# Two-layer hybrid transformer: softmax attention, retention heads and gated feed-forward network

A Trainium2 kernel in Tile, and a series of changes to it. Each change is traced through the code, then its result is given.

The kernel keeps the residual stream in eight `h` tiles of 128 features and runs `DEPTH` = 2 layers, each with four attention groups, four retention heads and a feed-forward part. The projection and feed-forward products are split into high and low F32R parts and done as three TensorE matmuls each, into PSUM tiles from `psum` (two slots of two banks) or `psum_a` (four single banks). Weights are loaded into `raw` buffers and converted job by job into single-slot tiles such as `whi0` and `whi1`, while attention and retention steps are woven between the projection steps. The feed-forward part works in six `ROUNDS`, some of which use `Pair` and `Unit` objects that park partial sums and join them later. Tracked dependencies on tiles and slots order the engines, and `pin` additionally keeps chosen instructions in program order.

## The inputs

The reference program's inputs, by name, type and shape:

~~~text
x: float32 [1, 512, 1024]
meta_tokens: float32 [16, 1024]
attn_norm: float32 [2, 1024]
w_in: float32 [2, 1024, 3592]
b_fgate: float32 [2, 8]
ret_gn: float32 [2, 512]
w_out: float32 [2, 1024, 1024]
ffn_norm: float32 [2, 1024]
w_gate: float32 [2, 1024, 2816]
w_up: float32 [2, 1024, 2816]
w_down: float32 [2, 2816, 1024]
final_norm: float32 [1024]
~~~

## The kernel

This version passes the check below. Parts that the changes do not touch are left out, as marked.

~~~python
import math
from contextlib import ExitStack
import numpy as np
import concourse.bass as bass
import concourse.tile as tile
from concourse import mybir
from concourse._compat import with_exitstack
F32 = mybir.dt.float32
F32R = mybir.dt.float32r
AF = mybir.ActivationFunctionType
ALU = mybir.AluOpType
D = 1024
NK = D // 128
SEQ = 512
META = 16
T = SEQ + META
DEPTH = 2
FH = 8
FP = FH // 2
RH = 4
DFF = 2816
NF = DFF // 128
ROUNDS = ((0, 2), (2, 6), (6, 10), (10, 14), (14, 18), (18, 22))
PLAIN = 2
SEVENTHS = (1, 2, 3, 4)
SEVEN = (0, 1, 2, 3)
HB = NK // 2
EPS = 1e-6
NBLK = SEQ // 128
TP = 128 * (NBLK + 1)
GAMMA = tuple(1.0 - 2.0 ** (-5 - h) for h in range(RH))
NEG = -1.0e30
HALF = T // 2
PSTEP = 416
UP = 1
LEAD = 14
@with_exitstack
def hybrid_kernel(ctx, tc, x_t, w_in, w_fl, w_out, w_gate, w_up, w_down, vecs, b_fg, rope, decay, mask, ident, out_t):
    nc = tc.nc
    const = ctx.enter_context(tc.tile_pool(name="const", bufs=1))
    state = ctx.enter_context(tc.tile_pool(name="state", bufs=1))
    wp = ctx.enter_context(tc.tile_pool(name="wp", bufs=2))
    tmp = ctx.enter_context(tc.tile_pool(name="tmp", bufs=2))
    h = [state.tile([128, T], F32, name=f"h{k}") for k in range(NK)]
    idt = const.tile([128, 128], F32, name="idt")
    msk = const.tile([128, T], F32, name="msk")
    pick = const.tile([32 + FH, FH], F32, name="pick")
    vec = const.tile([128, vecs.shape[1]], F32, name="vec")
    nc.scalar.dma_start(vec, vecs)
    bfg = const.tile([FH, DEPTH], F32, name="bfg")
    ones = const.tile([128, 128], F32R, name="ones")
    nc.vector.memset(ones.bitcast(F32), 1.0)
    wide = tmp.tile([128, T], F32R, name="wide", tag="sg", bufs=1)[:, 0:512]
    nc.vector.memset(wide.bitcast(F32), 1.0)
    epsc = const.tile([128, 1], F32, name="epsc")
    nc.vector.memset(epsc, EPS)
    onec = const.tile([128, 1], F32, name="onec")
    nc.vector.memset(onec, 1.0)
    nc.gpsimd.memset(msk[:, 0:T - 128], 0.0)
    p_tiles, t_tiles, pm_tiles, v_tiles, end_tiles, q_tiles, k_tiles, f_tiles = [], [], [], [], [], [], [], []
    rot = {"pm": 0, "": 0}
    phase = {}
    def enter(name, side="left"):
        if side in phase:
            old, cm = phase.pop(side)
            cm.__exit__(None, None, None)
            phase.pop(old)
        if name:
            cm = tc.tile_pool(name=name, bufs=1, side=side, reuse_waits="tile")
            phase[side] = name, cm
            phase[name] = cm.__enter__()
    def enter_att(l):
        enter("att")
        enter("fox", "right")
        q_tiles[:] = [phase["fox"].tile([128, T], F32R, name=f"qo{s}") for s in range(2)]
        k_tiles[:] = [phase["fox"].tile([128, T], F32R, name=f"kc{s}") for s in range(2)]
        f_tiles[:] = [phase["fox"].tile([32 + FH, T], F32R, name="fs")]
        for s in range(2):
            rest = slice(64 * (1 - s), 64 * (2 - s))
            zero(l, k_tiles[s][rest].bitcast(F32))
            nc.gpsimd.memset(q_tiles[s][rest].bitcast(F32), 1.0)
        zero(l, f_tiles[0].bitcast(F32))
        p_tiles[:] = [phase["fox"].tile([128, PSTEP * NBLK + 128], F32, name="pr")]
        zero(l, ends(p_tiles[0])[96:128, :, META:2 * META])
        v_tiles[:] = [phase["fox"].tile([128, TP], F32, name=f"pd{i}") for i in range(2)]
        for t in v_tiles:
            zero(l, t[:, T:TP])
        t_tiles[:] = [phase["fox"].tile([128, NBLK + 1, T], F32R, name=f"pt{i}") for i in "hl"]
        for t in t_tiles:
            nc.gpsimd.memset(corners(t).bitcast(F32), 0.0)
        if l == 0:
            nc.gpsimd.memset(t_tiles[0][:, 4, 0:META].bitcast(F32), 0.0)
        pm_tiles[:] = [phase["att"].tile([32, 32], F32, name=f"pm{i}") for i in range(2)] if l == 0 else []
        for t in pm_tiles:
            zero(l, t)
        end_tiles[:] = [phase["att"].tile([128, META], F32R, name=f"re{i}") for i in range(2)]
        for t in end_tiles:
            zero(l, t.bitcast(F32))
    def ends(t):
        return t.rearrange("p (n c) -> p n c", c=2 * META)[:, 4::(PSTEP + 128) // (2 * META)]
    def corners(t):
        return t.rearrange("p j c -> p (j c)").rearrange("p (n c) -> p n c", c=META)[:, ::(T + 128) // META]
    def repeat(vt, c0, n, at):
        nc.scalar.copy(vt[:, at:at + 32 * n].rearrange("p (n c) -> p n c", c=32)[:, :, 0:META],
                       vt[:, c0:c0 + META].unsqueeze(1).broadcast_to([128, n, META]))
    def zero(l, t):
        nc.gpsimd.memset(t, 0.0)
    def take(lst, key):
# ... lines 109 to 111 left out
    def sv(t, real, p0=0, p1=128):
        if real:
            return t[p0:p1, META:T]
        return t[p0:p1, 0:T].rearrange("p (a b) -> p a b", a=2)
    def pv(ps, real, p0=0, p1=128):
        if real:
            return ps[p0:p1, 0, 0:SEQ]
        return ps[p0:p1, :, 0:HALF]
    def pieces(real):
# ... lines 121 to 125 left out
    def split(hi, lo, src, pinned=False):
        return [pin(f, pinned).ins for f in (nc.scalar.copy(hi, src), nc.vector.tensor_sub(lo, src, hi.bitcast(F32)))]
    jobs = []
    later = set()
    def fetch(j):
        job = jobs[j]
        if "load" in job:
            job["load"]()
        elif "raw" not in job:
            n = job["src"].shape[1]
            job["raw"] = wp.tile([128, NK, 128], F32, name="raw", tag="raw", bufs=4)
            if j > 1:
                nc.sync.dma_start(job["raw"], job["src"]) if n == NK else \
                    nc.sync.dma_start(job["raw"][:, 0:n], job["src"])
    def slot(i):
        pool, n, size = (phase["ring"], f"f{i - 2}", HB) if i > 1 else (wp, f"{i}", NK)
        return [pool.tile([128, size, 128], F32R, name=p + n, tag=p + n, bufs=1) for p in ("whi", "wlo")]
# ... lines 143 to 145 left out
    def convert(j, upto=NK, pinned=False):
# ... lines 147 to 163 left out
        while job["split"] < min(n, upto):
# ... lines 165 to 176 left out
            job["split"] = c1
    def dense_steps(src, parts, pool=False, banks=False, ahead=(1, 4), own=None, wait=None, far=False, after=None):
        j = len(jobs)
        jobs.append({"src": src, "pool": pool, "own": own, "after": after})
        def chunk(k0, k, n, xs, cols, ps, done):
            def go():
                convert(j)
                if k == 0:
                    t = [psum_a() for _ in cols] if banks else psum()
                    ps.append(t)
                    ps.append(t if banks else [t[:, b] for b in range(2)])
                size = jobs[j]["w"][0][0]
                _, hi, lo = jobs[j]["w"][(k0 + k) // size]
                wk = (k0 + k) % size
                xh, xl = xs(k)
                for i, (w, x) in enumerate(((hi, xh), (hi, xl), (lo, xh))):
                    for b, (c0, c1) in enumerate(cols):
                        nc.tensor.matmul(ps[1][b][:, 0:c1 - c0], w[:, wk, :], x[:, c0:c1],
                                         start=(k == 0 and i == 0), stop=(k == n - 1 and i == 2))
                if k == n - 1:
                    done(ps[0]) if wait is None else wait.append((ps[0], done))
                for half, at_step in enumerate(ahead):
                    if k0 + k == at_step:
                        convert(j + 1, 4 * half + 4)
                        if far:
                            convert(j + 2, 4 * half + 4)
# ... lines 203 to 215 left out
    def spread(steps, a, b):
        d = (b - a) / max(len(steps) - 1, 1)
        return [(a + (i + (0.8 if f in later else 0)) * d, f) for i, f in enumerate(steps)]
    def merge(base, *placed):
        todo = sorted((p for group in placed for p in group), key=lambda p: p[0])
        out = []
        for i, f in enumerate(base):
            while todo and todo[0][0] <= i:
                out.append(todo.pop(0)[1])
            out.append(f)
        return out + [f for _, f in todo]
    def banks(ffn):
# ... lines 228 to 231 left out
        phase["banks"] = cms = [tc.tile_pool(name=n, bufs=k, space=bass.MemoryType.PSUM, reuse_waits="tile") for n, k in (("psd", 2), ("psa", 4))]
# ... lines 233 to 235 left out
    def bank_tile(key, n, i, shape):
# ... lines 237 to 242 left out
        return phase[key].tile([128, *shape], F32, name=tag, tag=tag, bufs=bufs)
    def psum(i=None):
        return bank_tile("psd", 2, i, (2, 512))
    def psum_a(i=None):
        return bank_tile("psa", 4, i, (512,))
    tags = {"tq": ("w", 4), "xsw": ("w", 4), "sq": ("w", 4), "sd": ("w", 4), "ol": ("w", 4), "z": ("w", 4),
            "z2": ("w", 4), "sqh": ("sqh", 1), "sql": ("sql", 1), "ge": ("nwt", 1), "r": ("w", 4),
            "sg": ("sg", 1), "R": ("R", 1), "nwt": ("nwt", 1), "ss": ("nwt", 1)}
    def tt(name, dt=F32):
        tag, bufs = tags[name]
        return tmp.tile([128, T], dt, name=name, tag=tag, bufs=bufs)
    def at(tag, dt=F32R, shape=(128, T), bufs=None):
        return phase["att"].tile(list(shape), dt, name=tag, tag=tag, bufs=bufs)
    def fft(tag, dt=F32R, shape=(128, T), bufs=None):
        return phase["ffn"].tile(list(shape), dt, name=tag, tag=tag, bufs=bufs)
# ... lines 258 to 292 left out
    RSC = -1.0 / (2.0 * D)
    FULL = ((0, HALF), (HALF, T))
    REAL = ((META, T),)
    def pin(f, pinned=True):
        if pinned:
            tc.keep_in_program_order(f)
        return f
    def scale_split(st, gcol, cols, then=None):
        c = slice(cols[0][0], cols[-1][1])
        st["x"] = []
        for k in range(NK):
            xh = state.tile([128, T], F32R, name=f"xh{k}", tag=f"xh{k}")
            xl = state.tile([128, T], F32R, name=f"xl{k}", tag=f"xl{k}")
# ... lines 306 to 312 left out
            if then and k in then:
                then[k]()
    def squares(st, cols, pinned=False, att=True):
        c = slice(cols[0][0], cols[-1][1])
        acc = tt("ss")
# ... lines 318 to 336 left out
    def mix_tile(i):
        return at(f"mxh{i}"), at(f"mxl{i}")
    V_ATTN, V_FFN, V_FIN, V_GN = 0, 2 * NK, 4 * NK, 5 * NK
    ROWS = ((0, 64), (64, 128))
    def load_gates(l, st):
        st["wfr"] = wp.tile([128, NK, FH], F32, name="wfr", tag="wfr", bufs=1)
# ... lines 343 to 383 left out
    LOGS = "natural_log_exp_and_others"
    ROOTS = "abs_reciprocal_sqrt_and_small"
# ... lines 386 to 398 left out
    def fox_dense(l, g, ly, real, st):
        QC = REAL if real else FULL
# ... lines 401 to 450 left out
    def fox_steps(g, st, ly, real):
# ... lines 452 to 454 left out
        def values():
            st["v"] = [at(f"vv{s}", shape=(128, 5, 128)) for s in range(2)]
            for j0, n, p3 in transpose_into(st["vt"], KOFF):
                for s in range(2):
# ... lines 459 to 462 left out
                    nc.vector.tensor_sub(v[:, :, b0:b1], p3[:, :, a0:a1], v[:, :, a0:a1].bitcast(F32))
            st["mt"] = at("mixt", F32)
        def span(b):
            nq = META if b < 0 else 128
            nk = META if b < 0 else META + 128 * (b + 1)
            return nq, nk, (0 if b < 0 else META + 128 * b)
        def scores(s, b):
            nq, nk, q0 = span(b)
            m0 = T - max(nk, 128)
            segs = FULL if nk == T else ((0, nk),)
            pt = take(pm_tiles, "pm") if b < 0 else p_tiles[0][:, PSTEP * b:PSTEP * b + nk]
            mins = []
            normalise()
            for c0, c1 in segs:
                sc = psum_a()
                for i, (qq, kk) in enumerate(zip(st["q"][s], st["k"][s])):
                    nc.tensor.matmul(sc[0:nq, 0:c1 - c0], qq[:, q0:q0 + nq], kk[:, c0:c1],
                                     start=(i == 0), stop=(i == 1))
                nm = tmp.tile([128, 1], F32, name="nmax", tag="nmax", bufs=6)
                with tc.high_priority():
                    nc.vector.tensor_tensor_reduce(pt[0:nq, c0:c1], sc[0:nq, 0:c1 - c0], msk[0:nq, m0 + c0:m0 + c1],
                                                   -1.0, 3.0e38, ALU.add, ALU.min, nm[0:nq])
                mins.append(nm)
            nmax = mins[0]
            if len(mins) > 1:
                nc.vector.tensor_tensor(nmax, mins[0], mins[1], ALU.min)
            if b < 0:
                rsum = tmp.tile([META, 1], F32, name="rsum", tag="rsum", bufs=4)
            else:
                if (s, b) == (0, 0):
                    st["sums"] = tmp.tile([128, NBLK, 2], F32, name="sums", tag="sums")
                rsum = st["sums"][:, b, s:s + 1]
            pr = pt[0:nq, 0:nk]
            nc.scalar.activation(pr, pr, AF.Exp, bias=nmax[0:nq], scale=-1.0, accum_out=rsum)
            info[s, b] = pt
            if b == blocks[-1]:
                st["ends"] = at("pe", F32, (32, NBLK, 32), 2)
                nc.vector.transpose(st["ends"], ends(p_tiles[0])[96:128])
            if b < 0:
                info["open"] = (pr, rsum)
            elif (s, b) == todo[-1]:
                nc.vector.reciprocal(st["sums"], st["sums"])
                st["rows"] = tt("tq")
                nc.scalar.copy(st["rows"][:, 0:SEQ].rearrange("p (b s d) -> p b s d", b=NBLK, s=2),
                               st["sums"].unsqueeze(3).broadcast_to([128, NBLK, 2, 64]))
        def normalise():
            if "open" in info:
                pr, rs = info.pop("open")
                nc.vector.reciprocal(rs, rs)
                nc.vector.tensor_scalar_mul(pr, pr, rs)
        def turn(s, b):
            nq, nk, q0 = span(b)
            pth, ptl = t_tiles
            if (s, b) == todo[-2]:
                normalise()
            if b < 0:
                e = at("pm", F32, (128, 32))[64:96]
                nc.vector.transpose(e, info[s, b])
                nc.scalar.copy(pth[64:64 + META, 4, 0:META], e[0:META, 0:META])
                nc.vector.tensor_sub(pth[96:96 + META, 4, 0:META], e[0:META, 0:META], pth[64:64 + META, 4, 0:META].bitcast(F32))
                return
            for j0, n, p3 in transpose_into(info[s, b], [128 * j for j in range(b + 1)]):
                split(pth[:, j0:j0 + n, q0:q0 + nq], ptl[:, j0:j0 + n, q0:q0 + nq], p3[:, :, 0:nq])
            if b == blocks[-1]:
                e = st["ends"][0:META, :, 32 - META:32]
                nc.scalar.copy(corners(pth)[0:META, 1:], e)
                nc.vector.tensor_sub(corners(ptl)[0:META, 1:4], e[:, 0:3], corners(pth)[0:META, 1:4].bitcast(F32))
                nc.vector.tensor_sub(pth[32:32 + META, 4, SEQ:T], e[:, 3], pth[0:META, 4, SEQ:T].bitcast(F32))
        def product(s):
            mt, v, pt = st["mt"], st["v"][s], t_tiles
            a0, a1 = ROWS[s]
            b0, b1 = ROWS[1 - s]
            ol = tt("ol")
            if not real:
                po = psum_a()
                nc.tensor.matmul(po[:, 0:META], v[:, 4, :], pt[0][:, 4, 0:META], start=True, stop=True)
                with tc.high_priority():
                    nc.scalar.copy(ol[a0:a1, 0:META], po[b0:b1, 0:META])
                    nc.vector.tensor_add(mt[a0:a1, 0:META], po[a0:a1, 0:META], ol[a0:a1, 0:META])
            po = psum_a()
            for j in range(5):
                c0 = max(0, KOFF[j] - META)
                for i, pp in enumerate(pt if j < 4 else pt[:1]):
                    nc.tensor.matmul(po[:, c0:SEQ], v[:, j, :], pp[:, j, META + c0:T],
                                     start=(j == 0 and i == 0), stop=(j == 4))
            with tc.high_priority():
                nc.scalar.copy(ol[a0:a1, META:T], po[b0:b1, :])
                nc.vector.tensor_add(mt[a0:a1, META:T], po[a0:a1, :], ol[a0:a1, META:T])
            if s == 1:
                rb = psum_a()
                for b in range(NBLK):
                    nc.tensor.transpose(rb[:, 128 * b:128 * b + 128], st["rows"][:, 128 * b:128 * b + 128], idt)
                nc.vector.tensor_mul(mt[:, META:T], rb, mt[:, META:T])
                mh, ml = mix_tile(2 * (g % 2))
                split(sv(mh, real), sv(ml, real), sv(mt, real))
                st["mix"] = (mh, ml)
        steps = []
        n = len(todo)
        lag = 3
        for i in range(n + lag):
            if i < n:
                steps.append(lambda a=todo[i]: scores(*a))
# ... lines 565 to 574 left out
    KOFF = (0, 128, 256, 384, SEQ)
    KLEN = (128, 128, 128, 128, META)
    def ret_dense(l, hd, ly, real, st, which, other):
        QC = REAL if real else FULL
        def rope_done(nm, rl):
            def go(ps):
                xsw = tt("xsw")
                nc.scalar.copy(sv(xsw, rl, 0, 64), pv(ps, rl, 64, 128))
                nc.scalar.copy(sv(xsw, rl, 64, 128), pv(ps, rl, 0, 64))
                nc.vector.tensor_mul(sv(xsw, rl), sv(xsw, rl), sv(ly["sr"], rl))
                t1 = tt("tq")
                nc.vector.tensor_mul(sv(t1, rl), pv(ps, rl), sv(ly["cr"], rl))
                nc.vector.tensor_add(sv(t1, rl), sv(t1, rl), sv(xsw, rl))
                th = at(nm + "h")
                tl = at(nm + "l")
                split(sv(th, rl), sv(tl, rl), sv(t1, rl))
                st[nm] = (th, tl)
# ... lines 592 to 597 left out
        def g_done(ps):
            sg = tt("sg")
            nc.vector.scalar_tensor_tensor(sv(sg, real), pv(ps, real), RSC, sv(ly["R"], real), ALU.mult, ALU.mult)
            st["sg"] = sg
            if hd > 1:
                with tc.issue_after(other["rounded"]) if hd == 2 else ExitStack():
                    silu(sv(sg, real), LOGS)
                return
            u, v = sv(tt("ge"), real), sv(at("gr", F32), real)
            x = sv(sg, real)
            nc.vector.tensor_scalar_max(u, x, -80.0)
            nc.scalar.activation(u, u, AF.Exp, scale=-1.0)
            nc.scalar.activation(v, u, AF.Ln, bias=onec)
            nc.scalar.activation(v, v, AF.Exp, scale=-1.0)
            st["open"] = u, v, x
# ... lines 613 to 617 left out
    def ret_steps(l, hd, st, real):
        QC = REAL if real else FULL
        qlo = META if real else 0
        kept = {}
        def values():
            vh = at("rvh", shape=(128, 5, 128))
            vl = at("rvl", shape=(128, 5, 128))
            mean = tmp.tile([128, 5, 1], F32, name="mean", tag="mean")
# ... lines 626 to 727 left out
        def head_norm():
            d = st["d"]
            r = col_rstd(st["parts"], 128, QC, "r", aside=hd == 2 and not real, mark=st)
            gn = tmp.tile([128, 1], F32, name="gn", tag="gn")
# ... lines 732 to 738 left out
        G = ((0,), (1,), (2, 3, 4))
        return [values] + [lambda g=g: scores(g) for g in G] + [lambda g=g: product(g) for g in G] + [weigh, head_norm, gate]
    def add_h(m, real, after=None):
        def go(ps):
            if isinstance(ps, list):
                for t, (c0, c1) in zip(ps, REAL if real else FULL):
                    nc.vector.tensor_add(h[m][:, c0:c1], t[:, 0:c1 - c0], h[m][:, c0:c1])
            else:
                with tc.high_priority():
                    add = nc.vector.tensor_add(sv(h[m], real), pv(ps, real), sv(h[m], real))
                if after is not None:
                    after["added", m] = add.ins
        return go
    def out_proj(l, rnd, mix, real, after=None):
        cols = REAL if real else FULL
        xs = lambda k: mix[k]["mix"]
# ... lines 755 to 760 left out
    def ffn(l, st, real, last):
        QC = REAL if real else FULL
        t0 = META if real else 0
        w = (T - t0) // 2
        HC = ((t0, t0 + w), (t0 + w, T))
# ... lines 766 to 773 left out
        def g_done(f):
            def go(ps):
                sg = tt("sg")
                if isinstance(ps, list):
                    for v, (c0, c1) in zip(ps, QC):
                        nc.vector.scalar_tensor_tensor(sg[:, c0:c1], v[:, 0:c1 - c0], RSC, st["R"][:, c0:c1],
                                                       ALU.mult, ALU.mult)
                else:
                    nc.vector.scalar_tensor_tensor(sv(sg, real), pv(ps, real), RSC, sv(st["R"], real), ALU.mult, ALU.mult)
                silu(sv(sg, real))
                sgs[f] = sg
            return go
        def u_done(f):
            def go(ps):
                u = tt("tq")
                with tc.high_priority() if f == PLAIN - 1 else ExitStack():
                    nc.vector.scalar_tensor_tensor(sv(u, real), pv(ps, real), RSC, sv(st["R"], real), ALU.mult, ALU.mult)
                nc.vector.tensor_mul(sv(u, real), sv(u, real), sv(sgs[f], real))
                fh, fl = act_tile(f)
                split(sv(fh, real), sv(fl, real), sv(u, real))
                acts[f] = (fh, fl)
            return go
        def x_forms(k):
            def go():
                if k == 0:
                    st["t"] = [[fft(f"t{p}{i}", shape=(128, 2, 4, w)) for p in "hl"] for i in range(2)]
                s = fft("S", F32, (128, 4, w), 2)
                sc = two(tt("z"))
                a, b = ((h[k][:, c0:c1], h[HB + k][:, c0:c1]) for c0, c1 in HC)
                g0, g1 = vcol(V_FFN + l * NK + k), vcol(V_FFN + l * NK + HB + k)
                with tc.issue_after(st["scaled"].ins) if real else ExitStack():
                    nc.scalar.activation(sc, two(h[k]), AF.Copy, scale=g0)
                nc.vector.tensor_sub(s[:, 0], sc[:, 1], sc[:, 0])
                for i, t in enumerate((sc[:, 1], s[:, 0])):
                    nc.vector.scalar_tensor_tensor(s[:, 1 + i], b[1], g1, t, ALU.mult, ALU.subtract)
                nc.vector.scalar_tensor_tensor(s[:, 3], a[1], g1, s[:, 2], ALU.mult, ALU.subtract)
                th, tl = (t[:, k % 2] for t in st["t"][k // 2])
                split(th, tl, s)
            return go
# ... lines 813 to 820 left out
        def place_jobs(steps):
# ... lines 822 to 834 left out
            for i, j in enumerate(order):
# ... lines 836 to 850 left out
                free[s] = final[j]
            def both(js, s):
                def go():
                    for j in js:
                        convert(j)
                    s()
# ... lines 857 to 862 left out
            def chunk(k):
                def go():
                    _, hi, lo = jobs[j]["w"][0]
                    xh, xl = x(k)
                    for i, (a, b) in enumerate(((hi, xh), (hi, xl), (lo, xh))):
                        nc.tensor.matmul(bank()[:, 0:b.shape[-1]], a[:, o + k, :], b, start=(fresh and k == 0 and i == 0),
                                         stop=(k == n - 1 and i == 2), skip_group_check=not (fresh and final))
                    if k == n - 1 and done:
                        done()
                go.use = j, 1
                return go
# ... lines 874 to 907 left out
        def form(r, n):
            return lambda k: forms[r, n, k]
        def act_block(f0, row, col):
            return lambda k: [two(t)[:, col] for t in acts[f0 + 2 * row + k]]
        class Pair:
# ... lines 913 to 917 left out
            def load(self):
                if "r" not in self.t:
                    t = self.t["r"] = wp.tile([128, NK, 128], F32, name="raw", tag="raw", bufs=4)
# ... lines 921 to 944 left out
                def go():
                    if n not in self.t:
                        if n in (6, 5):
                            ps = self.t["both"] = psum(self.other())
                            self.t[6], self.t[5] = ps[:, 0], ps[:, 1]
                        else:
                            self.t[n] = psum_a(spare(n in (2, 4)))
                    return self.t[n]
                return go
            def move(self, n, back):
                def go():
                    self.bank(n)()
                    if n in (6, 5):
                        o, v = shared()[:, self.p, 1:3], self.t["both"][:, :, 0:w]
                    else:
                        o, v = self.home(n), self.t[n][:, 0:w]
                    with tc.high_priority():
                        nc.scalar.copy(o, v) if back else nc.scalar.copy(v, o)
# ... lines 963 to 980 left out
        class Unit:
# ... lines 982 to 991 left out
            def load(self):
                if "a" not in self.t:
                    for n, src, pool, tag, bufs in (("a", w_gate, wp, "raw", 4), ("b", w_up, phase["ffn"], "fraw", 2)):
                        self.t[n] = pool.tile([128, NK, 128], F32, name=tag, tag=tag, bufs=bufs)
                        nc.sync.dma_start(self.t[n], src[l, self.f])
            def make1(self, i):
                def go(hi, lo):
                    with tc.issue_after(st["ready"]) if self.f == PLAIN else ExitStack():
                        splits(hi, lo, self.t["a"][:, HB * i:HB * i + HB])
# ... lines 1001 to 1014 left out
                def go(hi, lo):
                    a, b = (self.t[n][:, HB * i:HB * i + HB] for n in "ab")
                    with tc.high_priority(60) if self.f == PLAIN else ExitStack():
                        if i == 0:
                            nc.vector.tensor_sub(b, a, b)
                        splits(hi, lo, b)
# ... lines 1021 to 1026 left out
                def go():
                    if n not in self.t:
                        if "order" not in st:
                            st["order"], st["zy"] = [rot["psa"] + i for i in range(4)], rot["psd"]
                        if n == "x":
                            self.t["x"] = psum_a(st["order"][self.f % 2])
                        else:
                            ps = self.t["zy"] = psum(st["zy"] + self.f)
                            self.t["z"], self.t["y"] = ps[:, 0], ps[:, 1]
                    return self.t[n]
                return go
            def keep(self, i):
                def go():
                    z, y, x = (self.bank(n)()[:, 0:w] for n in "zyx")
                    with tc.high_priority():
                        if i == 0:
                            nc.scalar.copy(z, x)
                        elif i == 1:
                            self.t["e"] = fft("e", F32, (128, 272), 2)[:, 0:w]
                            nc.scalar.copy(self.t["e"], y)
                        elif i == 2:
                            nc.vector.tensor_add(y, x, self.t["e"])
                        else:
                            nc.vector.tensor_add(self.t["e"], x, self.t["e"])
# ... lines 1051 to 1075 left out
            def head(self):
                x, z = (self.bank(n) for n in "xz")
                return (product(self.w1[0], 0, x_block(0, 0), x, True, False, done=self.keep(0)),
                        product(self.w1[1], 0, x_block(1, 0), z, False, True))
            def rows(self):
                x, y = (self.bank(n) for n in "xy")
                return (product(self.w2, HB, t_form(0), y, True, False, done=self.keep(1)),
# ... lines 1083 to 1086 left out
        def down_jobs(p, f0, f1):
            n = f1 - f0
            t = {}
            def load():
                if t:
                    return
                t["r"] = wp.tile([128, NK, 128], F32, name="raw", tag="raw", bufs=4)
# ... lines 1094 to 1100 left out
            if last and n == HB and p == 3:
                t1 = []
                for s, j in enumerate(js):
                    jobs[j]["home"] = lambda s=s: room(t1, s)
            for j in js:
                if n == HB and not last and p:
                    jobs[j]["late"] = (0, 1) if p == 1 else (2, 3, 4)
            return [(j, 0) for j in js]
        def room(t, s):
            if not t:
                t.append(fft("tl1", shape=(128, 2, 4, w)).rearrange("p a b c -> p (a b c)")[:, 0:4 * HB * 128].rearrange("p (i a b) -> p i a b", i=4, a=HB))
            return t[0][:, 2 * s], t[0][:, 2 * s + 1]
        def quarter(j, p, f0, i, col):
            t = {}
            o = two(h[2 * p + i])[:, col]
            def bank():
                if not t:
                    t[0] = psum_a(spare(col))
                return t[0]
            def move(back):
                def go():
                    v = bank()[:, 0:w]
                    with tc.high_priority():
                        nc.scalar.copy(o, v) if back else nc.scalar.copy(v, o)
                return go
            return [move(False)], product(j, 2 * i, lambda k: [two(t)[:, col] for t in acts[f0 + k]], bank, False, True, 2, move(True))
        def apply(p):
            b = two(h[2 * p + 1])
            nc.vector.tensor_sub(b[:, 0], b[:, 0], b[:, 1])
        def down(j, m, f0, f1):
            n = f1 - f0
            ps = []
            banks = m == NK - 1
            def chunk(k):
                def go():
                    if k == 0:
                        ps.append([psum_a() for _ in HC] if banks else psum())
                    cols = QC if real else HC
                    t = ps[0] if banks else [ps[0][:, b] for b in range(2)]
                    _, hi, lo = jobs[j]["w"][0]
                    fh, fl = acts[f0 + k]
                    for i, (a, b) in enumerate(((hi, fh), (hi, fl), (lo, fh))):
                        for v, (c0, c1) in enumerate(cols):
                            nc.tensor.matmul(t[v][:, 0:c1 - c0], a[:, k, :], b[:, c0:c1], start=(k == 0 and i == 0), stop=(k == n - 1 and i == 2))
                    if k == n - 1 and banks:
                        for v, (c0, c1) in zip(t, HC):
                            nc.vector.tensor_add(h[m][:, c0:c1], v[:, 0:c1 - c0], h[m][:, c0:c1])
                    elif k == n - 1:
                        nc.vector.tensor_add(sv(h[m], real), pv(ps[0], real), sv(h[m], real))
                go.use = j, 2
                return go
            return [chunk(k) for k in range(n)]
# ... lines 1153 to 1164 left out
        for r, (f0, f1) in enumerate(ROUNDS):
            for f in range(f0, f1):
# ... lines 1167 to 1181 left out
                u.last()
                y, x2, x3, y2, x4 = u.rows()
                k2 = [u.keep(2)]
                if r - 1 in SEVENTHS:
                    pair = Pair(r - 1, p, lambda f=f: st["zy"] + f + 1)
                    d, b = pair.steps()
                    late = [[lambda r=r, k=k: fourth_form(r, k)] if r in SEVENTHS and f == f1 - 1 else [] for k in range(2)]
                    e = [[g] for g in ends] or [[]] * 7
                    steps += b[1] + b[2] + y + e[0] + b[6] + x2 + e[1] + d[1] + (z + d[2] if f == f0 else d[2] + z) + k2 + e[2] + b[7] + d[6] + d[5] + e[3] + d[7] + b[4] + x3 + e[4] + y2 + e[5] + b[3] + d[4] + late[0] + follow(f) + x4 + e[6] + d[3] + late[1]
                    ends = pair.joins() if r - 1 == SEVENTHS[-1] else []
                    continue
                j = down_jobs(p, g0, g1)[0][0]
# ... lines 1194 to 1198 left out
                steps.append(lambda p=p: apply(p))
            fills = [(p, f0, f1) for p in range(NK // 2)]
        n = f1 - f0
        js = [j for p, _, _ in fills for j in down_jobs(p, f0, f1)]
        def turn_banks():
            rot["psa"], rot["psd"] = st["order"][3], st["zy"] + NF
        steps.append(turn_banks)
        def woven(groups, n0):
            g = groups[:n0]
            return [f for p in g for f in p[:-1]] + [p[-1] for p in g] + [f for p in groups[n0:] for f in p]
        if not last:
            steps += merge(woven([down(js[m][0], m, f0, f1) for m in range(NK)], 2), [(2 * i + 1, g) for i, g in enumerate(ends)])
        else:
            PA, PB = (t0, t0 + 272), (t0 + 272, T)
            ca, cb = slice(*PA), slice(*PB)
            na, nb = PA[1] - PA[0], PB[1] - PB[0]
            fin = {}
            adds = []
            def add_part(m, c0, c1, bank):
                def go():
                    adds.append((m, bank()))
                    if c0 == t0 and m == 0:
                        return
                    for i, ps in adds:
                        f = nc.vector.tensor_add(h[i][:, c0:c1], ps[:, 0:c1 - c0], h[i][:, c0:c1])
                        if c0 > t0:
                            pin(f)
                    adds.clear()
                return go
            rnd = []
            for c0, c1 in (PA, PB):
                for m in range(NK):
                    ps = []
                    def bank(ps=ps, m=m, c0=c0):
                        if not ps:
                            if c0 == t0 and m < 2:
                                if "pair" not in fin:
                                    fin["pair"] = psum()
                                ps.append(fin["pair"][:, m])
                            else:
                                ps.append(psum_a())
                        return ps[0]
                    rnd.append(product(*js[m], lambda k, c0=c0, c1=c1: [t[:, c0:c1] for t in acts[f0 + k]],
# ... lines 1242 to 1245 left out
            def scale_b(*ms):
                for m in ms:
                    pin(nc.scalar.activation(fin["yb"][:, m], h[m][:, cb], AF.Copy, scale=gf[:, m:m + 1]))
            def square_b(m):
                if m == 0:
                    t, t2 = (fft("S", F32, (128, 4, w), 2) for _ in range(2))
                    fin["one"] = [t[:, i, 0:nb] for i in range(3)]
                    fin["acc"], fin["rb"], fin["tb"] = (t2[:, i, 0:nb] for i in range(3))
                    d = fin["acc"]
                elif m < NK - 3:
                    fin["sq", m] = d = tt("sq")[:, 0:nb]
                else:
                    d = fin["one"][m - NK + 3]
                pin(nc.scalar.activation(d, h[m][:, cb], AF.Square))
            def sum_b(m):
                pin(nc.vector.tensor_add(fin["acc"], fin["acc"], fin["sq", m]))
            def out(y, r, k, c0, c1):
                pair = r.unsqueeze(1).broadcast_to([128, 2, c1 - c0])
                pin(nc.vector.tensor_mul(y, y, pair))
                nc.sync.dma_start(out_t[k:k + 2, :, c0 - META:c1 - META].rearrange("k p c -> p k c"), y)
            def out_a(k):
                out(fin["ya"][k // HB][:, k % HB:k % HB + 2], fin["ra"], k, *PA)
            def out_b(k):
                out(fin["yb"][:, k:k + 2], fin["rb"], k, *PB)
            def root(r, v):
                pin(nc.scalar.activation(r, v, AF.Abs_reciprocal_sqrt, bias=epsc, scale=1.0 / D))
            def newton(i, r, v, a):
                if i == 0:
                    pin(nc.scalar.activation(a, r, AF.Square) if r is fin.get("rb") else nc.vector.tensor_mul(a, r, r))
                elif i == 1:
                    pin(nc.vector.scalar_tensor_tensor(a, v, D * EPS, a, ALU.add, ALU.mult))
                else:
                    pin(nc.vector.scalar_tensor_tensor(r, a, 3.0 * D, r, ALU.subtract, ALU.mult))
            def sums(v, parts):
                for i, t in enumerate(parts):
                    nc.tensor.matmul(v, ones if t.dtype == F32R else ones.bitcast(F32), t, start=(i == 0), stop=(i == len(parts) - 1))
            def after_a():
                fin["ya"] = [fft(f"th{i}", F32, (128, HB, na)) for i in range(2)]
                fin["yb"] = fft("tl0", F32, (128, NK, nb))
                acc = tt("ss")
                for m in range(NK):
                    sq = tt("sq") if m else acc
                    nc.scalar.activation(sq[:, ca], h[m][:, ca], AF.Square)
                    if m:
                        nc.vector.tensor_add(acc[:, ca], acc[:, ca], sq[:, ca])
                    scale_a(m)
                hi, lo = tt("sqh", F32R), tt("sql", F32R)
                nc.scalar.copy(hi[:, ca], acc[:, ca])
                fin["a"] = (hi[:, ca], lo[:, ca], acc[:, ca])
            def after_0():
                hi, lo, acc = fin["a"]
                pin(nc.vector.tensor_sub(lo, acc, hi.bitcast(F32)))
                square_b(0)
            def after_1():
                square_b(1)
            def after_2():
                fin["va"] = psum_a()[:, 0:na]
                sums(fin["va"], fin["a"][0:2])
                fin["ra"], fin["ta"] = (fft("e", F32, (128, 272), 2)[:, 0:na] for _ in range(2))
# ... lines 1305 to 1307 left out
            def after_3():
                for i in range(3):
                    newton(i, fin["ra"], fin["va"], fin["ta"])
                sum_b(2)
                square_b(3)
# ... lines 1313 to 1324 left out
            def after_7():
                square_b(7)
                v = psum_a()[:, 0:nb]
                sums(v, [fin["one"][0], fin["acc"]] + fin["one"][1:])
                out_a(2)
                out_a(4)
                out_a(6)
                scale_b(3)
                root(fin["rb"], v)
                newton(0, fin["rb"], v, fin["tb"])
                scale_b(4, 5, 6, 7)
                for i in range(1, 3):
                    newton(i, fin["rb"], v, fin["tb"])
                for k in range(0, NK, 2):
                    out_b(k)
            end = NK * n
            places = [(end, after_a)] + [(end + n * (i + 1), f) for i, f in enumerate(
                (after_0, after_1, after_2, after_3, after_4, after_5, after_6, after_7))]
            steps += merge(rnd, places, [(2 * i + 1, g) for i, g in enumerate(ends)])
        for i in range(HB):
            steps.insert(NK + 4 + 7 * i, x_forms(i))
        steps.insert(NK + 4, lambda: g_done(0)(held[0]))
        steps.insert(NK + 4, lambda: rstd(st, QC))
        steps.insert(4, lambda: squares(st, QC, False, False))
        return place_jobs(steps)
    gf = const.tile([128, NK], F32, name="gf")
    nc.vector.tensor_scalar_mul(gf, vec[:, V_FIN:V_FIN + NK], RSC)
    def layer(l):
        real = l == DEPTH - 1
        QC = REAL if real else FULL
# ... lines 1355 to 1357 left out
        def ropes():
            for i, n in enumerate(("cr", "sr")):
                t = at(n, F32)
                nc.sync.dma_start(t, rope[i])
                nc.vector.scalar_tensor_tensor(t, t, RSC, ly["R"], ALU.mult, ALU.mult)
# ... lines 1363 to 1365 left out
        def rd(hd, which):
            return ret_dense(l, hd, ly, real, ret[hd], which, ret[RH - 1])
        mixes = [[fox[0], ret[0], fox[1], ret[1]], [fox[2], ret[2], fox[3], ret[3]]]
        fs = [fox_steps(g, fox[g], ly, real) for g in range(FP)]
        rs = [ret_steps(l, hd, ret[hd], real) for hd in range(RH)]
        plan = []
        def start():
            if l == 0:
                idle = psum_a()
                for i in range(10):
                    nc.tensor.matmul(idle[:, 0:128] if i < 2 else idle, ones, ones if i < 2 else wide, start=True, stop=True)
                def piece(queue, c0, c1):
                    for j in range(2):
                        fetch(j)
                        queue.dma_start(jobs[j]["raw"][:, c0:c1], jobs[j]["src"][:, c0:c1])
                piece(nc.scalar, 0, 2)
                nc.scalar.preload_act_table_set(LOGS)
                for k in range(NK):
                    nc.sync.dma_start(h[k], x_t[k])
                    if k in (1, 3):
# ... lines 1386 to 1388 left out
                def parts(k):
                    for j in range(2):
                        convert(j, upto[k], True)
                scale_split(ly, V_ATTN, FULL, {k: lambda k=k: parts(k) for k in upto})
                gate_weights(0, ly, True)
            else:
                scale_split(ly, V_ATTN + l * NK, FULL)
# ... lines 1396 to 1409 left out
        def aside():
            for i, (ps, done) in enumerate(ly["wait"]):
                t = tt("tq")
                pin(nc.scalar.copy(sv(t, False), pv(ps, False)))
# ... lines 1414 to 1424 left out
        plan += v + [ropes]
        def ret_places(hd, *places):
            f = rs[hd]
            return list(zip(places, (f[0], f[1], f[2], f[4], f[3], f[5], f[6], f[7], f[8], f[9])))
# ... lines 1429 to 1471 left out
def kernel(x, meta_tokens, attn_norm, w_in, b_fgate, ret_gn, w_out, ffn_norm, w_gate, w_up, w_down, final_norm):
# ... lines 1473 to 1512 left out
    for n, v in ins.items():
        v = np.ascontiguousarray(v)
        arrays[n] = v
        args.append(nc.dram_tensor(n, v.shape, mybir.dt.from_np(v.dtype), kind="ExternalInput").ap())
    args.append(nc.dram_tensor("out_t", (NK, 128, SEQ), F32, kind="ExternalOutput").ap())
# ... lines 1518 to 1523 left out
~~~

## The check

Each version is built for the chip and then run in the instruction-level simulator with its race detector on. The run must end, and the outputs must be finite and agree with the reference within bounds. A version can fail by a data race (a PSUM bank conflict among them), a semaphore race, a deadlock, NaN or inf, wrong values, a read of memory that it has not written, or a refusal by the build. The simulator fills memory that was never written with NaN and refuses most reads of bytes that still belong to an earlier tile. Tile gives a tile its slot at its first write; tiles of one tag take their slots in the order in which the code first writes them, while other ready work may be reordered; a deadlock over slots is found when the kernel is built.

## Change 1, to the kernel above

~~~diff
--- before.py
+++ after.py
@@ -1130,7 +1130,6 @@
         def down(j, m, f0, f1):
             n = f1 - f0
             ps = []
-            banks = m == NK - 1
             def chunk(k):
                 def go():
                     if k == 0:
~~~

The change deletes the assignment `banks = m == NK - 1` from `down`, so the tests of `banks` inside `chunk` take the name from an enclosing scope. Two things are to be checked: whether `banks` as `chunk` now finds it is bound and selects a sound PSUM path for every `m`, and whether `psum_a` can supply the banks that the groups interleaved by `woven` hold at once.

With the assignment gone, `banks` inside `chunk` resolves to `def banks(ffn):` of `hybrid_kernel`. A function object is true, so all eight `m` take `[psum_a() for _ in HC]`. The call of `down` stands under `if not last`, in layer 0, where `real` is false and `HC` is (0, 264), (264, 528). Each tile is 512 fp32 wide, one bank, and takes 264 columns. Its first matmul alone has `start`, and the Trainium skill's page "PSUM — Partial Sum Buffer" says that this clears bits only in its own bank. The two adds over `zip(t, HC)` cover all 528 columns of `h[m]`. The name is bound and its path is sound.

The pool list has `("psa", 4)`. `woven(..., 2)` writes chunks 0 to 2 of group 0, chunks 0 to 2 of group 1, then both last chunks, then groups 2 to 7 singly. Two open groups hold 2 + 2 = 4 banks, exactly the supply. Their last chunks contain the adds that release those banks, and both are written before group 2 asks for any. No wait among the groups points forward, so every `h[m]` receives its full sum.

Verdict: it passes the check.

Result: the version passed the check.

## Change 2, to the kernel above

~~~diff
--- before.py
+++ after.py
@@ -57,7 +57,7 @@
     onec = const.tile([128, 1], F32, name="onec")
     nc.vector.memset(onec, 1.0)
     nc.gpsimd.memset(msk[:, 0:T - 128], 0.0)
-    p_tiles, t_tiles, pm_tiles, v_tiles, end_tiles, q_tiles, k_tiles, f_tiles = [], [], [], [], [], [], [], []
+    p_tiles, t_tiles, pm_tiles, v_tiles, end_tiles, q_tiles, k_tiles, f_tiles, sum_tiles = [], [], [], [], [], [], [], [], []
     rot = {"pm": 0, "": 0}
     phase = {}
     def enter(name, side="left"):
@@ -93,6 +93,8 @@
         pm_tiles[:] = [phase["att"].tile([32, 32], F32, name=f"pm{i}") for i in range(2)] if l == 0 else []
         for t in pm_tiles:
             zero(l, t)
+        sum_tiles[:] = [phase["att"].tile([128, NBLK, 32], F32, name="ssum")]
+        zero(l, sum_tiles[0])
         end_tiles[:] = [phase["att"].tile([128, META], F32R, name=f"re{i}") for i in range(2)]
         for t in end_tiles:
             zero(l, t.bitcast(F32))
@@ -489,9 +491,7 @@
             if b < 0:
                 rsum = tmp.tile([META, 1], F32, name="rsum", tag="rsum", bufs=4)
             else:
-                if (s, b) == (0, 0):
-                    st["sums"] = tmp.tile([128, NBLK, 2], F32, name="sums", tag="sums")
-                rsum = st["sums"][:, b, s:s + 1]
+                rsum = sum_tiles[0][:, b, s:s + 1]
             pr = pt[0:nq, 0:nk]
             nc.scalar.activation(pr, pr, AF.Exp, bias=nmax[0:nq], scale=-1.0, accum_out=rsum)
             info[s, b] = pt
@@ -501,10 +501,18 @@
             if b < 0:
                 info["open"] = (pr, rsum)
             elif (s, b) == todo[-1]:
-                nc.vector.reciprocal(st["sums"], st["sums"])
-                st["rows"] = tt("tq")
-                nc.scalar.copy(st["rows"][:, 0:SEQ].rearrange("p (b s d) -> p b s d", b=NBLK, s=2),
-                               st["sums"].unsqueeze(3).broadcast_to([128, NBLK, 2, 64]))
+                sums = sum_tiles[0]
+                nc.vector.reciprocal(sums[:, :, 0:2], sums[:, :, 0:2])
+                st["rows"] = tt("tq")[0:32, 0:SEQ]
+                turn_sums(0, 64)
+        def turn_sums(q0, q1):
+            rows = st["rows"].rearrange("s (b t) -> s b t", b=NBLK)
+            for q in range(q0, q1, 32):
+                nc.vector.transpose(rows[:, :, q:q + 32], sum_tiles[0][q:q + 32])
+        def spread_sums():
+            st["all"] = at("sall", F32, (128, SEQ))
+            for i in range(2):
+                nc.scalar.dma_start(st["all"][64 * i:64 * i + 64], st["rows"][i:i + 1].unsqueeze(1).broadcast_to([1, 64, SEQ]))
         def normalise():
             if "open" in info:
                 pr, rs = info.pop("open")
@@ -515,6 +523,8 @@
             pth, ptl = t_tiles
             if (s, b) == todo[-2]:
                 normalise()
+                turn_sums(64, 128)
+                spread_sums()
             if b < 0:
                 e = at("pm", F32, (128, 32))[64:96]
                 nc.vector.transpose(e, info[s, b])
@@ -549,10 +559,7 @@
                 nc.scalar.copy(ol[a0:a1, META:T], po[b0:b1, :])
                 nc.vector.tensor_add(mt[a0:a1, META:T], po[a0:a1, :], ol[a0:a1, META:T])
             if s == 1:
-                rb = psum_a()
-                for b in range(NBLK):
-                    nc.tensor.transpose(rb[:, 128 * b:128 * b + 128], st["rows"][:, 128 * b:128 * b + 128], idt)
-                nc.vector.tensor_mul(mt[:, META:T], rb, mt[:, META:T])
+                nc.vector.tensor_mul(mt[:, META:T], st["all"], mt[:, META:T])
                 mh, ml = mix_tile(2 * (g % 2))
                 split(sv(mh, real), sv(ml, real), sv(mt, real))
                 st["mix"] = (mh, ml)
@@ -1331,16 +1338,15 @@
                 out_a(6)
                 scale_b(3)
                 root(fin["rb"], v)
-                newton(0, fin["rb"], v, fin["tb"])
                 scale_b(4, 5, 6, 7)
-                for i in range(1, 3):
+                for i in range(3):
                     newton(i, fin["rb"], v, fin["tb"])
                 for k in range(0, NK, 2):
                     out_b(k)
             end = NK * n
             places = [(end, after_a)] + [(end + n * (i + 1), f) for i, f in enumerate(
                 (after_0, after_1, after_2, after_3, after_4, after_5, after_6, after_7))]
-            steps += merge(rnd, places, [(2 * i + 1, g) for i, g in enumerate(ends)])
+            steps += merge(rnd, places)
         for i in range(HB):
             steps.insert(NK + 4 + 7 * i, x_forms(i))
         steps.insert(NK + 4, lambda: g_done(0)(held[0]))
@@ -1372,8 +1378,8 @@
         def start():
             if l == 0:
                 idle = psum_a()
-                for i in range(10):
-                    nc.tensor.matmul(idle[:, 0:128] if i < 2 else idle, ones, ones if i < 2 else wide, start=True, stop=True)
+                for _ in range(9):
+                    nc.tensor.matmul(idle, ones, wide, start=True, stop=True)
                 def piece(queue, c0, c1):
                     for j in range(2):
                         fetch(j)
~~~

The change replaces the PE transposes of the softmax sums with vector transposes and broadcasting DMAs, omits `ends` from the last layer's `merge`, and alters the warm-up matmuls and `newton` order. Two things are to be checked: whether `turn_sums` reads each group's own reciprocals from the shared `sum_tiles`, and whether every step left in `ends` is still emitted in the last layer.

`scores` puts the sums of head `s`, block `b` in `sum_tiles[0][:, b, s:s + 1]`, and at `todo[-1]` the reciprocal is taken in place, followed by `turn_sums(0, 64)`. `turn_sums(64, 128)` uses `st["rows"]`, which that same step creates. The transposes put head `s` on row `s`, and `spread_sums` copies row `i` to the 64 partitions of `ROWS[i]`. One tile carries these accesses, so a later `accum_out` waits for transposes written before it. This place holds.

`ends` is set from `pair.joins()` only when `r - 1 == SEVENTHS[-1]`, so at `r` = 5, for `f` = 18 to 21. Each pass emits the previous pass's list as `e[0]` to `e[6]` and then replaces it. Four lists are made and three are emitted in the loop; the fourth, seven steps of the last `Pair`, remains.

In the last layer `merge(rnd, places)` no longer takes it, so those steps are never called. The partial sums which that `Pair` parked through `move` stay unjoined, and the final norm reads incomplete blocks of `h`: the output is finite and wrong.

Verdict: it gives wrong values.

Result: the version gave wrong values.

~~~text
output 0 (1, 512, 1024): relative error 3.969e-01 (under 2e-2 is asked for); farthest at (0, 349, 929): 12.962210655212402 for 0.5201131105422974
~~~

## Change 3, to the kernel above

~~~diff
--- before.py
+++ after.py
@@ -1271,7 +1271,7 @@
                 pin(nc.scalar.activation(r, v, AF.Abs_reciprocal_sqrt, bias=epsc, scale=1.0 / D))
             def newton(i, r, v, a):
                 if i == 0:
-                    pin(nc.scalar.activation(a, r, AF.Square) if r is fin.get("rb") else nc.vector.tensor_mul(a, r, r))
+                    pin(nc.vector.tensor_mul(a, r, r))
                 elif i == 1:
                     pin(nc.vector.scalar_tensor_tensor(a, v, D * EPS, a, ALU.add, ALU.mult))
                 else:
@@ -1331,9 +1331,8 @@
                 out_a(6)
                 scale_b(3)
                 root(fin["rb"], v)
-                newton(0, fin["rb"], v, fin["tb"])
                 scale_b(4, 5, 6, 7)
-                for i in range(1, 3):
+                for i in range(3):
                     newton(i, fin["rb"], v, fin["tb"])
                 for k in range(0, NK, 2):
                     out_b(k)
~~~

The change computes the square in `newton` on the vector engine for both halves and moves the first `newton` call for `fin["rb"]` behind `scale_b(4, 5, 6, 7)`. Two things are to be checked: whether `fin["tb"]` holds the square of `fin["rb"]` before the later `newton` steps use it, and whether the pinned instructions of `after_7` can all issue in the new program order.

`root(fin["rb"], v)` runs on ScalarE and writes slice 1 of `t2`; `fin["tb"]` is slice 2, and each uses 240 of 256 columns, so they do not overlap. `newton(0, ...)` now writes `a` as `r` times `r` on VectorE, step 1 reads that `a` with `v`, and step 2 reads the result. `for i in range(3)` writes them in this order, and each read carries a tracked dependency on the write before it, across engines and within one. `fin["tb"]` therefore holds the square when step 1 reads it. For `fin["ra"]` the old test already chose `tensor_mul`.

In `after_7` the pinned ScalarE order is `square_b(7)`, `scale_b(3)`, `root`, `scale_b(4, 5, 6, 7)`. The pinned VectorE order is three `out_a`, three `newton` steps, four `out_b`. `scale_b` reads `h[m]` and `gf` and writes `fin["yb"]`, so it needs nothing from `newton`. `newton(0, ...)` needs `root`, which stands before those scalings, and `root` needs the matmuls of `sums`, fed by `square_b(7)`. `out_b` needs only earlier work. Every wait points backward, so all pinned instructions issue.

Verdict: it passes the check.

Result: the version passed the check.

## Change 4, to the kernel above

~~~diff
--- before.py
+++ after.py
@@ -57,7 +57,7 @@
     onec = const.tile([128, 1], F32, name="onec")
     nc.vector.memset(onec, 1.0)
     nc.gpsimd.memset(msk[:, 0:T - 128], 0.0)
-    p_tiles, t_tiles, pm_tiles, v_tiles, end_tiles, q_tiles, k_tiles, f_tiles = [], [], [], [], [], [], [], []
+    p_tiles, t_tiles, pm_tiles, v_tiles, end_tiles, q_tiles, k_tiles, f_tiles, sum_tiles = [], [], [], [], [], [], [], [], []
     rot = {"pm": 0, "": 0}
     phase = {}
     def enter(name, side="left"):
@@ -93,6 +93,8 @@
         pm_tiles[:] = [phase["att"].tile([32, 32], F32, name=f"pm{i}") for i in range(2)] if l == 0 else []
         for t in pm_tiles:
             zero(l, t)
+        sum_tiles[:] = [phase["att"].tile([128, NBLK, 32], F32, name="ssum")]
+        zero(l, sum_tiles[0])
         end_tiles[:] = [phase["att"].tile([128, META], F32R, name=f"re{i}") for i in range(2)]
         for t in end_tiles:
             zero(l, t.bitcast(F32))
@@ -489,9 +491,7 @@
             if b < 0:
                 rsum = tmp.tile([META, 1], F32, name="rsum", tag="rsum", bufs=4)
             else:
-                if (s, b) == (0, 0):
-                    st["sums"] = tmp.tile([128, NBLK, 2], F32, name="sums", tag="sums")
-                rsum = st["sums"][:, b, s:s + 1]
+                rsum = sum_tiles[0][:, b, s:s + 1]
             pr = pt[0:nq, 0:nk]
             nc.scalar.activation(pr, pr, AF.Exp, bias=nmax[0:nq], scale=-1.0, accum_out=rsum)
             info[s, b] = pt
@@ -501,10 +501,18 @@
             if b < 0:
                 info["open"] = (pr, rsum)
             elif (s, b) == todo[-1]:
-                nc.vector.reciprocal(st["sums"], st["sums"])
-                st["rows"] = tt("tq")
-                nc.scalar.copy(st["rows"][:, 0:SEQ].rearrange("p (b s d) -> p b s d", b=NBLK, s=2),
-                               st["sums"].unsqueeze(3).broadcast_to([128, NBLK, 2, 64]))
+                sums = sum_tiles[0]
+                nc.vector.reciprocal(sums[:, :, 0:2], sums[:, :, 0:2])
+                st["rows"] = tt("tq")[0:32, 0:SEQ]
+                turn_sums(0, 64)
+        def turn_sums(q0, q1):
+            rows = st["rows"].rearrange("s (b t) -> s b t", b=NBLK)
+            for q in range(q0, q1, 32):
+                nc.vector.transpose(rows[:, :, q:q + 32], sum_tiles[0][q:q + 32])
+        def spread_sums():
+            st["all"] = at("sall", F32, (128, SEQ))
+            for i in range(2):
+                nc.scalar.dma_start(st["all"][64 * i:64 * i + 64], st["rows"][i:i + 1].unsqueeze(1).broadcast_to([1, 64, SEQ]))
         def normalise():
             if "open" in info:
                 pr, rs = info.pop("open")
@@ -515,6 +523,8 @@
             pth, ptl = t_tiles
             if (s, b) == todo[-2]:
                 normalise()
+                turn_sums(64, 128)
+                spread_sums()
             if b < 0:
                 e = at("pm", F32, (128, 32))[64:96]
                 nc.vector.transpose(e, info[s, b])
@@ -549,10 +559,7 @@
                 nc.scalar.copy(ol[a0:a1, META:T], po[b0:b1, :])
                 nc.vector.tensor_add(mt[a0:a1, META:T], po[a0:a1, :], ol[a0:a1, META:T])
             if s == 1:
-                rb = psum_a()
-                for b in range(NBLK):
-                    nc.tensor.transpose(rb[:, 128 * b:128 * b + 128], st["rows"][:, 128 * b:128 * b + 128], idt)
-                nc.vector.tensor_mul(mt[:, META:T], rb, mt[:, META:T])
+                nc.vector.tensor_mul(mt[:, META:T], st["all"], mt[:, META:T])
                 mh, ml = mix_tile(2 * (g % 2))
                 split(sv(mh, real), sv(ml, real), sv(mt, real))
                 st["mix"] = (mh, ml)
@@ -1207,7 +1214,7 @@
             g = groups[:n0]
             return [f for p in g for f in p[:-1]] + [p[-1] for p in g] + [f for p in groups[n0:] for f in p]
         if not last:
-            steps += merge(woven([down(js[m][0], m, f0, f1) for m in range(NK)], 2), [(2 * i + 1, g) for i, g in enumerate(ends)])
+            steps += woven([down(js[m][0], m, f0, f1) for m in range(NK)], 2)
         else:
             PA, PB = (t0, t0 + 272), (t0 + 272, T)
             ca, cb = slice(*PA), slice(*PB)
@@ -1271,7 +1278,7 @@
                 pin(nc.scalar.activation(r, v, AF.Abs_reciprocal_sqrt, bias=epsc, scale=1.0 / D))
             def newton(i, r, v, a):
                 if i == 0:
-                    pin(nc.scalar.activation(a, r, AF.Square) if r is fin.get("rb") else nc.vector.tensor_mul(a, r, r))
+                    pin(nc.vector.tensor_mul(a, r, r))
                 elif i == 1:
                     pin(nc.vector.scalar_tensor_tensor(a, v, D * EPS, a, ALU.add, ALU.mult))
                 else:
~~~

The change replaces the PE transposes of the softmax sums with vector transposes and broadcasting DMAs, omits `ends` from the `merge` of the non-last layer, and squares on the vector engine in `newton`. Two things are to be checked: whether all steps held in `ends` still run when `last` is false, and whether `st["all"]` carries each head's reciprocals on the partitions that `mt` expects.

`ends` is filled by `pair.joins()` only where `r - 1 == SEVENTHS[-1]`, which is `r` = 5, with `f` running from 18 to 21. Every such pass first emits the list left by the pass before it, as `e[0]` to `e[6]`, and then stores its own. Four lists arise and three are emitted inside the loop. The seven steps of the last `Pair` are still in `ends` when the loop ends, and for layer 0 the `merge` around `woven` was what placed them. The new line adds only the `down` groups, so these seven steps are never called.

`scores` writes column `s` of block `b`, the transposes move head `s` to row `s`, and `spread_sums` copies row `i` to partitions 64`i` to 64`i` + 63, which are `ROWS[i]`. Columns run block by block, as `mt[:, META:T]` does, so `st["all"]` is right. The vector square in `newton` computes the same `r * r`.

The first place decides. The last `Pair`'s partial sums, parked by `move`, stay unjoined in layer 0, `h` enters layer 1 incomplete, and the output is finite but wrong.

Verdict: it gives wrong values.

Result: the version gave wrong values.

~~~text
output 0 (1, 512, 1024): relative error 6.387e-01 (under 2e-2 is asked for); farthest at (0, 425, 848): 10.990860939025879 for -2.771810531616211
~~~
